# A change to a kernel

A Trainium2 kernel in raw Bass. Each change is traced through the code before it is run; then its result is given, and at the end why.

## The inputs

From the reference program:

~~~python
D_MODEL = 1024
BATCH = 1
SEQ = 256
DEPTH = 2
HEAD_DIM = 64
HGRN_WIDTH = D_MODEL // 4
HGRN_HEADS = HGRN_WIDTH // HEAD_DIM
HGRN_KEY_DIM = HEAD_DIM
HGRN_VAL_DIM = HEAD_DIM
HGRN_KEY_WIDTH = HGRN_HEADS * HGRN_KEY_DIM
HGRN_CHUNK = 64
ATTN_WIDTH = 3 * D_MODEL // 8
ATTN_HEADS = ATTN_WIDTH // HEAD_DIM
DILATED_PAIRS = ((128, 1), (512, 4), (2048, 16))
ATTN_BLOCK = 128
NUM_BUCKETS = 32
MAX_DISTANCE = 2048
SSM_WIDTH = D_MODEL - HGRN_WIDTH - ATTN_WIDTH
SSM_HEADS = SSM_WIDTH // HEAD_DIM
SSM_GROUPS = 2
SSM_STATE = 128
SSM_CONV = 4
SSM_CHUNK = 64
SSM_CONV_CH = SSM_WIDTH + 2 * SSM_GROUPS * SSM_STATE
MIX_WIDTH = HGRN_WIDTH + ATTN_WIDTH + SSM_WIDTH
IN_SIZES = (HGRN_KEY_WIDTH, HGRN_KEY_WIDTH, HGRN_WIDTH, HGRN_WIDTH, ATTN_WIDTH, ATTN_WIDTH, ATTN_WIDTH, SSM_WIDTH, SSM_CONV_CH, SSM_HEADS)
IN_COLS = 2 * HGRN_KEY_WIDTH + 2 * HGRN_WIDTH + 3 * ATTN_WIDTH + SSM_WIDTH + SSM_CONV_CH + SSM_HEADS
PEER_HEADS = 8
PEER_NKEYS = 128
PEER_DKEY = 128
def setup_inputs(seed=0):
    out = dict(first_inputs(seed))
    for name, value in second_inputs(seed + 1).items():
        if name != "x":
            out[name + "_2"] = value
    return out
def setup_inputs(seed=0):
    import zlib
    import numpy as np
    out = dict(_drawn_inputs(seed))
    spreads = {}
    factors = {'hgrn_norm_w': 5.056,
     'q_norm_w': 8.0,
     'k_norm_w': 8.0,
     'rel_bias': 2.783,
     'ssm_d': 4.402,
     'ffn_norm_w': 8.0,
     'ret_gn_2': 8.0,
     'sg_ln_2': 8.0,
     'norm_xa_2': 8.0,
     'norm_mem_2': 8.0,
     'norm_ffn_2': 3.745,
     'final_norm_2': 2.852}
    for name, (base, spread) in spreads.items():
        noise = np.random.default_rng([zlib.crc32(name.encode()), seed]).standard_normal(out[name].shape)
        drawn = base * np.exp(spread * noise) if base else spread * noise
        out[name] = jnp.asarray(drawn.astype(out[name].dtype))
    for name, factor in factors.items():
        out[name] = (out[name] * factor).astype(out[name].dtype)
    return out
~~~

## The kernel

This version passes the check below. Parts that the changes do not touch are left out, as marked.

~~~python
from collections import defaultdict
from contextlib import ExitStack, contextmanager
import numpy as np
import concourse.bass as bass
from concourse import mybir
ALU = mybir.AluOpType
ACT = mybir.ActivationFunctionType
AX = mybir.AxisListType
F32 = mybir.dt.float32
F32R = mybir.dt.float32r
U32 = mybir.dt.uint32
P = 128
T = 256
D = 1024
TT = T // P
KD = D // P
DEPTH = 2
# ... lines 18 to 20 left out
HEAD = 64
HG_HEADS, AT_HEADS, SS_HEADS = 4, 6, 6
HG_W, AT_W, SS_W = HG_HEADS * HEAD, AT_HEADS * HEAD, SS_HEADS * HEAD
GROUPS = 2
CONV_CH = SS_W + 2 * GROUPS * 128
CONV_TILES = CONV_CH // P
# ... lines 27 to 60 left out
HYBRID_BLOCKS = [
# ... lines 62 to 118 left out
CHUNKS = second_chunks()
# ... lines 120 to 138 left out
N_PHASE_CONST = max(N_HYBRID_CONST, N_SECOND_CONST)
class Steps:
    def __init__(self, before=None):
        self.known = before
        self.marks, self.per, self.turns, self.semaphores = {}, {}, {}, {}
class Program:
# ... lines 145 to 147 left out
    def count(self, name=None, stream=None):
        counted = stream or self.own_name
        self.counts[counted] += 1
        if name:
            name = self.named(name)
            assert name not in self.steps.marks, name
            self.steps.marks[name] = (counted, [(loop, base[counted]) for loop, _, base in self.path],
                                      self.counts[counted])
        return self.steps.semaphores[counted], 16 if stream else 1
# ... lines 157 to 185 left out
        mine = {name: i for name, i, _ in self.path}
# ... lines 187 to 203 left out
    def at(self, name, back=0):
        if self.steps.known is None:
            return self.steps.semaphores["dma_start"], 1
        marks = self.steps.known.marks
        if self.named(name) in marks:
            return self.value(*marks[self.named(name)], back)
        last = [f"{name}@hybrid{DEPTH - 1}"]
        return self.value(*marks[next(k for k in (name, *last) if k in marks)], back)
    def mine(self, lag=0):
        loops = [(loop, base[self.own_name]) for loop, _, base in self.path]
        return self.value(self.own_name, loops, self.counts[self.own_name] - lag)
# ... lines 215 to 239 left out
        at = 2 * (T + P) + REL + n * P
# ... lines 241 to 244 left out
        at = h * (T + P)
# ... lines 246 to 248 left out
    at = 4 * (T + P)
# ... lines 250 to 255 left out
def build(nc, dram, out, steps):
    ctx = ExitStack()
    with ctx:
# ... lines 259 to 263 left out
        X = sb("x_res", [P, TT, D])
        with nc.sbuf_tensor("h_t", [P, KD, T], F32) as HT:
            pass
        HT_LO = sb("h_t_lo", [P, KD, T], F32R)
        with nc.sbuf_tensor("ring_lo", [P, RAW_SLOTS, CHUNK_SIZE], F32R) as RAW_LO:
# ... lines 269 to 271 left out
        COMMON = sb("common_sb", [P, N_COMMON])
        with nc.sbuf_tensor("hot_second0", [P, GROUP, 2, P], F32R) as HOT2_EVEN:
            pass
        with nc.sbuf_tensor("h_t_expert", [P, KD, T], F32R) as HT_EXPERT:
            pass
        PHASE = sb("phase_sb", [P, max(N_PHASE_CONST, KD * T)])
        HPAR = sb("hybrid_params", [P, N_HYBRID])
        LB = sb("lower", [P, 16])
        STAT = sb("stat", [P, 128])
        with nc.sbuf_tensor("one_hot", [P, 3072], F32) as ONE:
            pass
        with nc.sbuf_tensor("hot_first", [P, 2, GROUP, P], F32R) as HOT1, \
                nc.sbuf_tensor("hot_mask", [P, GROUP, P], F32) as MASK:
            pass
        with nc.sbuf_tensor("out_hi", [P, OUT_SLOTS, D], F32R) as OUT_HI:
# ... lines 287 to 293 left out
        with nc.sbuf_tensor("out_lo", [P, OUT_SLOTS, D], F32R) as OUT_LO:
# ... lines 295 to 297 left out
        with nc.sbuf_tensor("arena", [P, 32768], F32) as ARENA:
# ... lines 299 to 311 left out
        with nc.sbuf_tensor("held_lo", [P, HELD, 512], F32R) as HELD_LO:
            pass
        DOWN_HI, DOWN_LO = sb("down_hi", [P, 2, 2 * D], F32R), sb("down_lo", [P, 2, 2 * D], F32R)
        UP_HI, UP_LO = sb("up_hi", [P, 2, 2 * D], F32R), sb("up_lo", [P, 2, 2 * D], F32R)
        with nc.sbuf_tensor("hk_t", [P, 2, T], F32) as HK, nc.sbuf_tensor("gate_parts", [P, T, 2], F32R) as PARTS, \
                nc.sbuf_tensor("late_b", [P, 2, GROUP * 64], F32) as LATE_B:
            pass
        with nc.sbuf_tensor("held_hi", [P, HELD_SLOTS, 512], F32R) as HELD_HI:
            pass
        HT_HI = sb("h_t_hi", [P, KD, T], F32R)
        PS = ctx.enter_context(nc.psum_tensor("ps", [P, 8, 512], F32))
        IDENT, FLIP = COMMON[:, 0:P], COMMON[:, P:2 * P]
# ... lines 324 to 335 left out
        def split(ap, pattern, **sizes):
            return ap.rearrange(pattern, **sizes)
        (SCR_,), after_scr = carve(0, TT * D)
        SCR = split(SCR_, "p (t d) -> p t d", t=TT)
        (HQ, FS, HV, KEY, QKN, U, XB, XC), score_at = carve(
            after_scr, 2 * T, 2 * T, TT * HG_W, 2 * T, TT * 768, TT * 1792, CONV_TILES * (T + 3), CONV_TILES * T)
        HQ, FS, KEY = (split(a, "p (c t) -> p c t", c=2) for a in (HQ, FS, KEY))
        HV, QKN, U = (split(a, "p (t n) -> p t n", t=TT) for a in (HV, QKN, U))
# ... lines 344 to 349 stand in the diff
        W128, W64 = (split(a, "p (c n s) -> p c n s", c=2, s=CHUNK) for a in decayed[0:2])
        LOGF = decayed[0]
        DECAYED = {span: decayed[2 + n] for n, span in enumerate(SPANS)}
        (MIX, BIAS, DT, DC, CD, HANK, QKT, SUM, RISE, GRAM, CROSS, RESET, DIAGONAL, ROOT), _ = carve(
            mix_at, TT * D, AT_HEADS * (T + P), 6 * T, T, TT * 64, AT_HEADS * T, 6 * T, 2 * T, 2 * T, 4 * T, 2 * T, 2 * T,
            TT * P, T)
        MIX = split(MIX, "p (t d) -> p t d", t=TT)
        DT = split(DT, "p (k t) -> p k t", k=6)
# ... lines 358 to 365 stand in the diff
        SQUARES = BIAS[:, 0:TT * SS_W].rearrange("p (t n) -> p t n", t=TT)
        (PQ, SC, SC2, CAND, EQ, TOPV, TOPI, TOPF, BESTI, KI, KF_, BESTV, OFF), end = carve(
# ... lines 368 to 370 left out
        PQ = split(PQ, "p (h t) -> p h t", h=PEER_HEADS)
        SC = split(SC, "p (t c n) -> p t c n", t=TT, c=HC)
        CAND, CAND2 = (split(a, "p (h n) -> p h n", h=PEER_HEADS) for a in (CAND, SC2))
# ... lines 374 to 397 left out
        QKVG, ZG, GT, QKR, R, VN, YC = (split(a, "p (t n) -> p t n", t=TT) for a in (QKVG, ZG, GT, QKR, R, VN, YC))
# ... lines 399 to 406 left out
        def hpar(name, a=0, b=None):
            o, n = HYBRID_PARAMS[name]
            return HPAR[:, o + a:o + (n if b is None else b)]
# ... lines 410 to 412 left out
        def weight_block(sp, blocks, tag, l, j):
            name, k0, k, c0, w = blocks[j]
            if j >= 2:
                sp.e.wait_ge(*sp.at(f"{tag}{j - 2}_mm"))
            for half in range(2):
                kk = k // 2
                first = half * kk
# ... lines 420 to 434 left out
        def split_block(sp, l, j, n):
# ... lines 436 to 438 left out
            name, _, _, c0, w = HYBRID_BLOCKS[j]
# ... lines 440 to 443 left out
        def front_high(a, *chunks):
            for j, n in chunks:
                g = FRONT.index((j, n))
                a.e.wait_ge(*a.at(f"h{j}c{n}_in"))
                if g >= FRONT_SLOTS:
                    a.e.wait_ge(*a.at("h{}c{}_mm".format(*FRONT[g - FRONT_SLOTS])))
                a.e.activation(front_hi(j, n), front_raw(j, n, RAW), ACT.Copy).then_inc(*a.count(f"h{j}c{n}_hi"))
# ... lines 451 to 455 left out
        def front_chunk(pe, j, n, tag, x, free=()):
# ... lines 457 to 462 left out
            last = KD // k - 1
# ... lines 464 to 482 left out
        def peer_block(sp, which, b, slot, l, name=None):
# ... lines 484 to 534 left out
        def enter_high(a, s, half):
            for t in range(TT):
                o = (slice(None), slice(4 * half, 4 * half + 4), slice(t * P, (t + 1) * P))
                a.e.wait_ge(*a.at(f"m{t}{half}@in{s}"))
                a.e.activation(HT_HI[o], HT[o], ACT.Copy).then_inc(*a.count(f"h{t}{half}@in{s}"))
# ... lines 540 to 585 left out
        def block_pieces(block):
            _, _, _, c0, w = block
# ... lines 588 to 608 left out
        def hybrid_pool(p):
            for l in p.layers("hybrid", DEPTH):
                p.e.wait_ge(*p.at("hybrid_start"))
                p.e.wait_ge(*p.mine())
                p.e.tensor_tensor(LB[:, 15:16], COMMON[:, 0:1], COMMON[:, 0:1], ALU.add).then_inc(*p.count())
                p.e.wait_ge(*p.at("bias_out"))
                p.e.dma_start(HANK, bass.AP(tensor=bias_rows.tensor, offset=0,
                                            ap=[[1, P], [REL, AT_HEADS], [1, T]])) \
                    .then_inc(*p.count("hank_in", "dma_bias_in"))
# ... lines 618 to 624 left out
                p.e.tensor_tensor(LB[:, 15:16], COMMON[:, 0:1], COMMON[:, 0:1], ALU.add).then_inc(*p.count())
# ... lines 626 to 631 left out
        def hybrid_scalar(a, l):
# ... lines 633 to 635 left out
            if l == 0:
                a.e.wait_ge(*a.at("bias_mm@in0"))
                a.e.activation(ONE[0:AT_HEADS, 0:REL], PS[0:AT_HEADS, 3, 0:REL], ACT.Copy).then_inc(*a.count("bias_sb@in0"))
# ... lines 639 to 649 left out
            front_high(a, (0, 3), (1, 0), (1, 1), (2, 0), (2, 1))
            if l == 0:
                a.e.wait_ge(*a.at("lower_off"))
# ... lines 653 to 659 stand in the diff
            for t in range(TT):
                a.e.activation(HV[:, t, :], PS[:, 2 + t, 0:HG_W], ACT.Copy, scale=STAT[:, 54 + t:55 + t]) \
                    .then_inc(*a.count("h1_ev" if t else None))
            front_high(a, (2, 2), (2, 3))
# ... lines 664 to 666 left out
            a.e.activation(W64, W64, ACT.Exp, scale=-1.0).then_inc(*a.count("decay64"))
# ... lines 668 to 673 left out
            def tokens_out(j):
                _, _, _, c0, w = HYBRID_BLOCKS[j]
                a.e.wait_ge(*a.at(f"h{j}_mm"))
                for t in range(TT):
                    a.e.activation(U[:, t, c0 - 768:c0 - 768 + w], PS[:, 2 * (j % 2) + t, 0:w], ACT.Copy,
                                   scale=STAT[:, 54 + t:55 + t]) \
# ... lines 680 to 687 left out
            a.e.activation(grams[0:CHUNK, :, :, CHUNK:P],
                           PS[0:CHUNK, 4:6, 0:T].rearrange("p i (n t) -> p i n t", t=CHUNK), ACT.Copy) \
                .then_inc(*a.count("merge64"))
            front_high(a, (3, 2), (3, 3))
            front_high(a, (4, 0), (4, 1))
            a.e.wait_ge(*a.at("gram32"))
            for s in (0, 64):
                a.e.activation(grams[s:s + 32, :, :, s + 32:s + 64],
# ... lines 696 to 707 stand in the diff
            for c in range(CONV_TILES):
                a.e.activation(XC[:, c, :], XC[:, c, :], ACT.Silu, bias=hpar("conv_b", c, c + 1)) \
# ... lines 710 to 712 left out
            a.e.activation(FS.rearrange("p c t -> p (c t)").rearrange("p (t n) -> p t n", t=TT),
                           U[:, :, 0:HG_W], ACT.Silu).then_inc(*a.count("g_silu"))
            a.e.wait_ge(*a.at("dec"))
# ... lines 716 to 726 stand in the diff
                for t, s in ((0, SCORE0), (1, SCORE1)):
                    c = t * AT_HEADS + h
                    a.e.activation(s[:, h, :], s[:, h, :], ACT.Exp, bias=STAT[:, c:c + 1],
                                   accum_out=STAT[:, 12 + c:13 + c]) \
                        .then_inc(*a.count(f"at_exp{h}" if t else None))
            for n in range(5):
                a.e.wait_ge(*a.at(f"pt{n}"))
                w = min(4, 18 - 4 * n) * P
                a.e.activation(PT.rearrange("p h k t -> p (h k t)")[:, n * 512:n * 512 + w], PS[:, PROB_BANKS[n], 0:w],
                               ACT.Copy).then_inc(*a.count(f"pt{n}_ev"))
# ... lines 737 to 739 left out
            a.e.activation(SZ, U[:, :, 1408:1792], ACT.Silu).then_inc(*a.count("z_silu"))
# ... lines 741 to 755 left out
            for j in (10, 11):
                a.e.wait_ge(*a.at(f"h{j}_mm"))
                for b in range(2):
                    h = 4 * (j - 10) + 2 * b
                    a.e.activation(PQ[:, h:h + 2, :].rearrange("p h t -> p (h t)"), PS[:, 2 * (j % 2) + b, :],
                                   ACT.Copy).then_inc(*a.count(f"h{j}_ev" if b else None))
            for t in range(TT):
                a.e.wait_ge(*a.at(f"key_mm{t}"))
                for b in range(4):
                    to = SC[:, t, :, :].rearrange("p (h c) n -> p h c n", c=2)[:, 4 * (b % 2):4 * (b % 2) + 4, b // 2, :]
# ... lines 766 to 770 left out
            for b in range(LEAD):
                act_out(b)
                if b in (2, 8):
                    t = int(b == 8)
                    a.e.wait_ge(*a.at(f"key_numbers{t}"))
                    for c in range(2):
                        half = HALF_KEYS[:, c, :, :].rearrange("p (h k) i -> p h k i", h=PEER_HEADS)
                        a.e.activation(half, TOPF.rearrange("p (h c) k -> p h c k", c=2)[:, :, c, 0::2].unsqueeze(2).broadcast_to(
                            [P, PEER_HEADS, TOPK, TOPK // 2]), ACT.Copy).then_inc(*a.count(f"half_keys{t}" if c else None))
# ... lines 780 to 782 left out
            def hot_high(n):
# ... lines 784 to 786 left out
                for j in range(GROUP):
                    at = n * GROUP + j
                    a.e.activation(HOT2[n % 2][:, j, 0, :], MASK[:, j, :], ACT.Copy,
                                   scale=PARTS[:, at, 0:1].bitcast(F32)) \
                        .then_inc(*a.count(f"hot_high{n}" if j == GROUP - 1 else None))
            def gates_high(s):
# ... lines 793 to 795 left out
                a.e.activation(early_gates(s), gate_sums(s, 0, 0), ACT.Copy).then_inc(*a.count())
                a.e.activation(late_of(s), gate_sums(s, 0, 1), ACT.Copy).then_inc(*a.count(f"high{s}"))
# ... lines 798 to 814 left out
            def high(which, slot, name):
                to = DOWN_HI if which == "down" else UP_HI
                a.e.activation(to[:, slot, :], raw(which, slot), ACT.Copy).then_inc(*a.count(name))
            def up_high(b, j):
# ... lines 819 to 823 left out
                a.e.activation(OUT_HI[:, out_slot(b, j), :], up_raw(b, j), ACT.Copy).then_inc(*a.count(f"up_hi{b}{j}"))
            for b in range(HELD):
# ... lines 826 to 828 left out
                if b + 1 in SPLIT:
# ... lines 830 to 833 left out
                    a.e.activation(held_slot(b + 1), act_of(b + 1), ACT.Copy).then_inc(*a.count(f"held_hi{b + 1}"))
                    up_high(b + 1, 1)
                if b == HELD - 10:
                    a.e.activation(HT_EXPERT[:, :, :], HT[:, :, :], ACT.Copy).then_inc(*a.count("ht_hi"))
# ... lines 838 to 847 left out
            def coef_high(b, name):
                a.e.activation(COEF_HI[:, b, :], GELU[:, b, :], ACT.Copy).then_inc(*a.count(name))
# ... lines 850 to 887 left out
        def hybrid_tensor(pe, l):
            if l == 0:
# ... lines 890 to 892 left out
                pe.e.matmul(PS[0:AT_HEADS, 3, 0:REL], STAT[0:BUCKETS, 0:AT_HEADS], PHASE[0:BUCKETS, 0:REL], start=True,
# ... lines 894 to 897 left out
            enter_turn(pe, l, 1, 1)
            for j, n in FRONT[1:6]:
# ... lines 900 to 911 stand in the diff
            def head_pairs():
# ... lines 913 to 921 left out
            def level(span, bank, free):
                pe.e.wait_ge(*pe.at(f"w{span}"))
                w = DECAYED[span].rearrange("p (c t) -> p c t", c=2)
# ... lines 925 to 931 stand in the diff
                                start=True, stop=True)
# ... lines 933 to 963 left out
            m.then_inc(*pe.count("hg_out"))
# ... lines 965 to 967 left out
            pe.e.wait_ge(*pe.at("hg_read"))
# ... lines 969 to 1008 left out
            m.then_inc(*pe.count("qk_t"))
            piece(6, 2)
            pe.e.wait_ge(*pe.at("qkt"))
# ... lines 1012 to 1026 stand in the diff
                h, k = divmod(n, 3)
                src = SCORE0[:, h, :] if k == 0 else SCORE1[:, h, (k - 1) * P:k * P]
# ... lines 1029 to 1084 left out
            def act_quarter(b, q):
# ... lines 1086 to 1088 left out
                j, first = divmod(q, 2)
# ... lines 1090 to 1192 left out
        def lower_bounds(v):
            off = LB[:, 6:10].rearrange("p (l c) -> p l c", l=DEPTH)
            v.e.wait_ge(*v.at("lower_exp"))
            v.e.tensor_tensor(LB[:, 0:2], LB[:, 6:8], LB[:, 8:10], ALU.add).then_inc(*v.count())
            v.e.wait_ge(*v.mine())
            v.e.reciprocal(LB[:, 0:2], LB[:, 0:2]).then_inc(*v.count())
# ... lines 1199 to 1202 left out
            v.e.tensor_tensor(LB[:, 10:12], LB[:, 6:8], LB[:, 6:8], ALU.subtract).then_inc(*v.count())
            v.e.tensor_tensor(LB[:, 12:14], LB[:, 6:8], LB[:, 8:10], ALU.add).then_inc(*v.count())
            v.e.wait_ge(*v.mine())
            v.e.tensor_tensor(LB[:, 12:14], LB[:, 12:14], LB[:, 6:8], ALU.subtract).then_inc(*v.count())
            v.e.wait_ge(*v.at("bias_mm@in0"))
        def hybrid_vector(v, l):
# ... lines 1209 to 1227 left out
            enter_low(v, l, 1, 0)
            if l:
# ... lines 1230 to 1235 stand in the diff
            if l == 0:
                front_low(v, (0, 2))
# ... lines 1238 to 1241 left out
            v.e.wait_ge(*v.at(f"rows@in{l}"))
            v.e.tensor_copy(ROOT, PS[:, 4, 0:T]).then_inc(*v.count(f"root@in{l}"))
# ... lines 1244 to 1249 stand in the diff
            v.e.tensor_tensor(FS, PS[:, 1, :].rearrange("p (c t) -> p c t", c=2), rows, ALU.mult) \
# ... lines 1251 to 1273 stand in the diff
            chunks = [a.rearrange("p (n s) -> p n s", s=CHUNK) for a in (SUM, LOGF)]
            v.e.tensor_tensor_scan(SUM, RESET, LOGF, 0.0, ALU.mult, ALU.add) \
                .then_inc(*v.count("sum"))
            v.e.wait_ge(*v.mine())
            def fall(span, to):
                n = T // span
                b = SUM.rearrange("p (n s) -> p n s", n=n)
                v.e.tensor_tensor(to, b, b[:, :, span - 1:span].broadcast_to([P, n, 2 * span]), ALU.subtract) \
                    .then_inc(*v.count(f"fall{span}"))
            v.e.tensor_tensor(W64.rearrange("p c n s -> p (c n) s"), chunks[0],
                              chunks[0][:, :, CHUNK - 1:CHUNK].broadcast_to([P, 8, CHUNK]), ALU.subtract) \
                .then_inc(*v.count("fall64"))
# ... lines 1286 to 1300 stand in the diff
            v.e.tensor_tensor(W128[:, :, 1, :], W64[:, :, 1, :], k4[:, :, 1, :], ALU.mult).then_inc(*v.count())
            v.e.tensor_tensor(W128[:, :, 2, :], rise[:, :, 2, :], q4[:, :, 2, :], ALU.mult).then_inc(*v.count())
# ... lines 1303 to 1321 left out
            def merge(n, span):
# ... lines 1323 to 1327 left out
                v.e.tensor_copy(LB[:, 14:15], COMMON[:, 0:1]).then_inc(*v.count())
                v.e.copy_predicated(grams, mask.bitcast(U32).unsqueeze(1).broadcast_to([P, 8, P]),
                                    PS[:, bank:bank + 2, :].rearrange("p i (n t) -> p (i n) t", t=P)) \
                    .then_inc(*v.count(f"merge{span}"))
# ... lines 1332 to 1341 stand in the diff
                conv(k, tiles, name)
            def gated_sums(t):
# ... lines 1344 to 1346 left out
            def group_squares(t):
# ... lines 1348 to 1352 left out
                v.e.tensor_reduce(STAT[:, 16 + 2 * t:18 + 2 * t], SQUARES[:, t, :].rearrange("p (g n) -> p g n", g=GROUPS),
                                  AX.X, ALU.add).then_inc(*v.count())
            early, late = (0, 1, 2, 3), (4, 5, 6)
# ... lines 1356 to 1359 left out
            for b in range(2):
                v.e.tensor_tensor(XB[:, 2 * b:2 * b + 2, 3:T + 3], PS[:, b, :].rearrange("p (c t) -> p c t", c=2), rows,
# ... lines 1362 to 1368 stand in the diff
            merge(3, MASKED[3])
            front_low(v, (4, 1))
            conv_step(2, early)
# ... lines 1372 to 1378 left out
            v.e.tensor_tensor(XB[:, 6, 3:T + 3], PS[:, 3, 0:T], ROOT, ALU.mult).then_inc(*v.count("h3_ev"))
            v.e.wait_ge(*v.mine())
            z, neg, soft, cum = (DT[0:SS_HEADS, k, :] for k in (1, 2, 3, 4))
            v.e.tensor_scalar(z, DT[0:SS_HEADS, 0, :], hpar("dt_bias")[0:SS_HEADS], None, ALU.add) \
                .then_inc(*v.count())
            v.e.wait_ge(*v.mine())
            v.e.scalar_tensor_tensor(neg, z, -1.0, z, ALU.mult, ALU.min).then_inc(*v.count("dt_neg"))
# ... lines 1386 to 1397 stand in the diff
            v.e.tensor_scalar(soft, neg, STAT[0:SS_HEADS, 56:57], -1.0, ALU.mult, ALU.mult).then_inc(*v.count())
            v.e.wait_ge(*v.mine())
            v.e.tensor_tensor_scan(cum, DT[0:SS_HEADS, 5, :], soft, 0.0, ALU.mult, ALU.add).then_inc(*v.count())
            v.e.wait_ge(*v.mine())
            v.e.tensor_copy(DC[0:SS_HEADS, :], cum).then_inc(*v.count())
            v.e.tensor_copy(DC[32:32 + SS_HEADS, :], neg).then_inc(*v.count("dc"))
# ... lines 1404 to 1410 stand in the diff
            v.e.wait_ge(*v.mine())
            v.e.wait_ge(*v.at("cum_rows"))
            mask = PHASE[:, T + P:2 * (T + P)]
# ... lines 1414 to 1422 left out
            for t in range(TT):
                x = PS[:, t, 0:SS_W].rearrange("p (h d) -> p h d", d=HEAD)
                v.e.tensor_tensor(XDT[:, t, :].rearrange("p (h d) -> p h d", d=HEAD), x,
# ... lines 1426 to 1431 stand in the diff
            v.e.tensor_scalar(STAT[:, 112:120], STAT[:, 112:120], 1.0 / HEAD, EPS, ALU.mult, ALU.add).then_inc(*v.count("hg_ms"))
            v.e.wait_ge(*v.at("dec_exp"))
            v.e.wait_ge(*v.at("bc"))
            for g in range(GROUPS):
                d = DEC[:, 3 * g:3 * g + 3, :]
# ... lines 1437 to 1450 stand in the diff
                                  U[:, t, 256:1024].rearrange("p (n d) -> p n d", d=HEAD),
                                  bc(STAT[:, 88 + 12 * t:100 + 12 * t], HEAD), ALU.mult) \
# ... lines 1453 to 1458 left out
            v.e.tensor_tensor(o.rearrange("p (n v) -> p n v", v=HEAD), o.rearrange("p (n v) -> p n v", v=HEAD),
                              bc(STAT[:, 120:128], HEAD), ALU.mult).then_inc(*v.count())
            v.e.wait_ge(*v.mine())
            v.e.wait_ge(*v.at("g_silu"))
# ... lines 1463 to 1482 stand in the diff
            v.e.wait_ge(*v.at("at_scores0"))
# ... lines 1484 to 1490 stand in the diff
            v.e.wait_ge(*v.at("at_exp5"))
# ... lines 1492 to 1494 left out
            for t in range(TT):
                v.e.tensor_tensor(MIX[:, t, HG_W:HG_W + AT_W].rearrange("p (h d) -> p h d", d=HEAD),
                                  PS[:, 5 + t, 0:AT_W].rearrange("p (h d) -> p h d", d=HEAD),
# ... lines 1498 to 1625 left out
        def add_to_x(v, tag, blocks, js):
            for j in js:
                c0 = blocks[j][3]
# ... lines 1629 to 1633 left out
        def top_keys(v, t):
            S = SC[:, t, :, :]
            v.e.wait_ge(*v.at(f"key_ev{t}"))
            def best(scores, spare, values, index, n):
                v.e.wait_ge(*v.mine())
                v.e.tensor_copy(LB[:, 14:15], COMMON[:, 0:1]).then_inc(*v.count())
# ... lines 1640 to 1642 left out
                v.e.tensor_copy(LB[:, 14:15], COMMON[:, 0:1]).then_inc(*v.count())
# ... lines 1644 to 1648 left out
                v.e.tensor_copy(LB[:, 14:15], COMMON[:, 0:1]).then_inc(*v.count())
# ... lines 1650 to 1652 left out
                v.e.tensor_copy(LB[:, 14:15], COMMON[:, 0:1]).then_inc(*v.count())
# ... lines 1654 to 1702 left out
            v.e.tensor_copy(LB[:, 14:15], COMMON[:, 0:1]).then_inc(*v.count())
            for c in range(2):
                v.e.copy_predicated(
# ... lines 1706 to 1708 left out
                    topf[:, :, c, 1::2].unsqueeze(2).broadcast_to([P, PEER_HEADS, TOPK, TOPK // 2])).then_inc(*v.count())
            for n, w in ((1, 4), (2, 2)):
                step = TOPK // 2 // w
                v.e.wait_ge(*v.mine())
                v.e.tensor_copy(LB[:, 14:15], COMMON[:, 0:1]).then_inc(*v.count())
# ... lines 1714 to 1720 left out
            v.e.tensor_copy(LB[:, 14:15], COMMON[:, 0:1]).then_inc(*v.count())
# ... lines 1722 to 1750 left out
        def load_chunk(sp, g):
            _, src, l, k0, k, c0, w = CHUNKS[g]
# ... lines 1753 to 1759 left out
        def split_scalar(a, g):
# ... lines 1761 to 1763 left out
            a.e.activation(W_HI[:, g % HI_SLOTS, :], RAW[:, g % RAW_SLOTS, :], ACT.Copy).then_inc(*a.count(f"c{g}_hi"))
# ... lines 1765 to 1770 left out
        def norm_squares(a, tag, ready, only=None, to=SCR):
            if not only:
                root_table(a)
            for t, half in PIECES:
                if only not in (None, half):
                    continue
                a.e.wait_ge(*a.at(ready[2 * half + t]))
# ... lines 1778 to 1804 left out
        def mix_turn(pe, half, ready):
            pe.e.wait_ge(*pe.at(ready))
# ... lines 1807 to 1826 left out
        def low_piece(v, tag, t, half, to=HT_LO):
# ... lines 1828 to 1831 left out
        def norm_low(v, tag, banks, weight, to=HT_LO):
# ... lines 1833 to 1840 left out
        def add_half(v, name, bank, half, last, first=None):
            for t in range(TT):
                v.e.wait_ge(*v.at(first if first and t == 0 else last))
# ... lines 1844 to 1857 left out
        def second_pool(p):
# ... lines 1859 to 1862 left out
            def after(name):
                p.e.wait_ge(*p.at(name))
                p.e.wait_ge(*p.mine())
                p.e.tensor_tensor(LB[:, 15:16], COMMON[:, 0:1], COMMON[:, 0:1], ALU.add).then_inc(*p.count())
# ... lines 1867 to 1884 left out
        def second_scalar(a):
# ... lines 1886 to 1891 left out
            def out_of_bank(to, bank, name, func=ACT.Copy, scale=1.0):
                a.e.activation(to, PS[:, bank, :], func, scale=scale).then_inc(*a.count(name))
# ... lines 1894 to 1908 left out
            for l in range(DEPTH):
# ... lines 1910 to 1945 left out
                for j in MIXED:
# ... lines 1947 to 1972 left out
                    to, c0, func = ((QKVG, 0, ACT.Copy) if j == 6 else (QKVG, 512, ACT.Copy) if j == 7 else
# ... lines 1974 to 2004 left out
                def softmax_exp(h):
                    a.e.wait_ge(*a.at(f"xm{l}{h}"))
                    for t in range(TT):
                        c = 2 * h + t
                        a.e.activation(SX[:, h, t, :], PS[:, 4 + h, t * T:(t + 1) * T], ACT.Exp,
                                       bias=STAT[:, 8 + c:9 + c], scale=1.0 / 16, accum_out=STAT[:, 16 + c:17 + c]) \
# ... lines 2011 to 2317 left out
        def second_vector(v):
# ... lines 2319 to 2370 left out
            for l in range(DEPTH):
# ... lines 2372 to 2455 left out
                for t in range(TT):
                    to = QKR[:, t, :].rearrange("p (g c n) -> p g c n", g=8, c=2)
# ... lines 2458 to 2723 left out
def layouts(i):
# ... lines 2725 to 2735 left out
    parts = {
# ... lines 2737 to 2739 left out
        "q_norm": columns(np.tile(i["q_norm_w"], (1, 2))), "k_norm": columns(np.tile(i["k_norm_w"], (1, 2))),
# ... lines 2741 to 2770 left out
~~~

## The check

Each version is built for the chip and then run in the instruction-level simulator with its race detector on. The run must end, and the outputs must be finite and agree with the reference within bounds. A version can fail by a data race, a semaphore race, a deadlock, NaN or inf, wrong values, a read of memory that it has not written, or a refusal by the build. The simulator fills memory that was never written with NaN and refuses most reads of bytes that still belong to an earlier tile. The race detector takes semaphore waits and drains, with what follows from them, as order. Queue order serves between TensorE's matmuls and transposes, except in the row-tile case below; on another engine it does not order a compute instruction's write after an earlier compute instruction's read, whatever the distance. It also counts as data races, when nothing orders them, two engines on one PSUM bank and 32-partition quadrant, reads included; two matmuls from different row tiles of one tiling mode into one bank and quadrant; and two Pool instructions in which different Q7 cores both read or both write the same 16 partitions, the cores being counted from each operand's start partition. A wait on an engine's compute instruction covers its earlier compute instructions. Most reads of SBUF or PSUM bytes last written under another tensor's name are refused, padding included.

## Change 1, to the kernel above

~~~diff
--- before.py
+++ after.py
@@ -344,6 +344,8 @@
         XB, XC = (split(a, "p (c t) -> p c t", c=CONV_TILES) for a in (XB, XC))
         (SCORE, PT, XDT, XSK, SZ), mix_at = carve(score_at, AT_HEADS * (T + P), AT_HEADS * 3 * P, *[TT * SS_W] * 3)
         PT = split(PT, "p (h k t) -> p h k t", h=AT_HEADS, k=3)
+        QKSQ = score_at + AT_HEADS * (T + P)
+        QKSQ = ARENA[:, QKSQ:QKSQ + 1536]
         XDT, XSK, SZ = (split(a, "p (t n) -> p t n", t=TT) for a in (XDT, XSK, SZ))
         decayed, end = carve(score_at + AT_HEADS * (T + P), *[2 * T] * 8)
         assert end <= mix_at
@@ -358,8 +360,8 @@
         CD = split(CD, "p (t n) -> p t n", t=TT)
         HANK = split(HANK, "p (h i) -> p h i", h=AT_HEADS)
         QKT = split(QKT, "p (c t) -> p c t", c=6)
-        SCORE1, BIAS1 = (split(a[:, 0:AT_HEADS * T], "p (h s) -> p h s", h=AT_HEADS) for a in (SCORE, BIAS))
-        SCORE0, BIAS0 = (split(a[:, AT_HEADS * T:], "p (h s) -> p h s", h=AT_HEADS) for a in (SCORE, BIAS))
+        SCORE1 = split(SCORE[:, 0:AT_HEADS * T], "p (h s) -> p h s", h=AT_HEADS)
+        SCORE0 = split(SCORE[:, AT_HEADS * T:], "p (h s) -> p h s", h=AT_HEADS)
         falls = mix_at + TT * D + AT_HEADS * (T + P) + 6 * T + T + TT * 64 + AT_HEADS * T + 6 * T
         (DECAYS,), _ = carve(falls, SS_HEADS * (T + P))
         DEC = split(DECAYS, "p (h s) -> p h s", h=SS_HEADS)
@@ -653,7 +655,14 @@
                 a.e.activation(LB[:, 6:10], LB[:, 6:10], ACT.Exp).then_inc(*a.count("lower_exp"))
             a.e.wait_ge(*a.at("forget_in"))
             a.e.activation(FS.rearrange("p c t -> p (c t)"), FS.rearrange("p c t -> p (c t)"), ACT.Sigmoid) \
-                .then_inc(*a.count("forget_gate"))
+                .then_inc(*a.count())
+            a.e.wait_ge(*a.at("range"))
+            a.e.wait_ge(*a.mine())
+            for c in range(2):
+                a.e.activation(FS[:, c, :], FS[:, c, :], ACT.Identity, bias=STAT[:, c:c + 1], scale=STAT[:, 2 + c:3 + c]) \
+                    .then_inc(*a.count("forget_gate" if c else None))
+            a.e.wait_ge(*a.mine())
+            a.e.activation(KEY, FS, ACT.Identity, bias=1.0, scale=-1.0).then_inc(*a.count("key"))
             a.e.wait_ge(*a.at("forget"))
             a.e.activation(LOGF, LOGF, ACT.Ln).then_inc(*a.count("log_forget"))
             a.e.wait_ge(*a.at("h1_mm"))
@@ -696,12 +705,22 @@
                                PS[s:s + 32, 6:8, :].rearrange("p i (n t) -> p i n t", t=P)[:, :, :, s + 32:s + 64],
                                ACT.Copy).then_inc(*a.count("merge32" if s else None))
             front_high(a, (4, 2), (4, 3))
+            def taps(first, last, ready):
+                a.e.wait_ge(*a.at(ready))
+                for c in range(first, last):
+                    a.e.activation(XC[:, c, :], XB[:, c, 0:T], ACT.Copy, scale=hpar("conv_w", c, c + 1)) \
+                        .then_inc(*a.count(f"tap{c}"))
+            taps(0, 4, "h2_ev")
             front_high(a, (5, 0), (5, 1))
+            taps(4, CONV_TILES, "h3_ev")
             a.e.wait_ge(*a.at("dt_neg"))
             a.e.activation(DT[0:SS_HEADS, 3, :], DT[0:SS_HEADS, 2, :], ACT.Exp).then_inc(*a.count())
             a.e.activation(STAT[0:SS_HEADS, 56:57], hpar("a_log")[0:SS_HEADS], ACT.Exp).then_inc(*a.count())
             a.e.wait_ge(*a.mine())
             a.e.activation(DT[0:SS_HEADS, 3, :], DT[0:SS_HEADS, 3, :], ACT.Ln, bias=1.0).then_inc(*a.count("dt_log"))
+            a.e.wait_ge(*a.at("hg_out"))
+            a.e.activation(SCORE[:, 0:512], PS[:, 4, :], ACT.Copy).then_inc(*a.count())
+            a.e.activation(SCORE[:, 512:1024], PS[:, 4, :], ACT.Square).then_inc(*a.count("hg_read"))
             tokens_out(4)
             front_high(a, (5, 2), (5, 3))
             a.e.wait_ge(*a.at("conv"))
@@ -716,11 +735,20 @@
             a.e.activation(DECAYS, DECAYS, ACT.Exp).then_inc(*a.count("dec_exp"))
             front_high(a, (6, 0), (6, 1))
             tokens_out(5)
+            a.e.wait_ge(*a.mine())
+            a.e.activation(QKSQ.rearrange("p (t n) -> p t n", t=TT), U[:, :, 256:1024], ACT.Square).then_inc(*a.count("qk_sq"))
             a.e.wait_ge(*a.at("hg_ms"))
             a.e.activation(STAT[:, 120:128], STAT[:, 112:120], ACT.Sqrt).then_inc(*a.count("hg_sd"))
             a.e.wait_ge(*a.at("qk_ms"))
             a.e.activation(STAT[:, 88:112], STAT[:, 64:88], ACT.Sqrt).then_inc(*a.count("qk_sd"))
-            front_high(a, (6, 2), (6, 3), (7, 0), (7, 1))
+            front_high(a, (6, 2), (6, 3))
+            a.e.wait_ge(*a.at("q_scale"))
+            a.e.wait_ge(*a.at("qk_t"))
+            for c0, c1, w in ((0, 2, STAT[:, 57:58]), (2, 3, STAT[:, 57:58]), (3, 4, hpar("k_norm")), (4, 6, hpar("k_norm"))):
+                a.e.activation(QKT[:, c0:c1, :].rearrange("p c t -> p (c t)"),
+                               PS[:, 5 + c0 // 2, (c0 % 2) * T:(c0 % 2) * T + (c1 - c0) * T], ACT.Copy, scale=w) \
+                    .then_inc(*a.count("qkt" if c1 == 6 else None))
+            front_high(a, (7, 0), (7, 1))
             tokens_out(6)
             a.e.wait_ge(*a.at("at_max"))
             for h in range(AT_HEADS):
@@ -900,12 +928,6 @@
                 if (j, n) == (0, 3):
                     root_rows(pe, l, DIAGONAL)
                 front_chunk(pe, j, n, f"@in{l}", (HT_HI, HT_LO), ["bias_sb@in0"] if l == 0 and j == 1 else ())
-            pe.e.wait_ge(*pe.at(f"root@in{l}"))
-            pe.e.wait_ge(*pe.at("hank_in"))
-            for h in range(AT_HEADS):
-                m = pe.e.matmul(PS[:, 4 + h // 2, (h % 2) * T:(h % 2 + 1) * T], FLIP, HANK[:, h, :], start=True,
-                                stop=True)
-            m.then_inc(*pe.count("flip"))
             def piece(j, n):
                 free = [f"h{j - 2}_ev"] + (["ss_read"] if j == 6 else [])
                 front_chunk(pe, j, n, f"@in{l}", (HT_HI, HT_LO), free if n == 0 else ())
@@ -925,7 +947,7 @@
                 gram(f"gram{span}", w, w, bank, free)
             piece(2, 0)
             piece(2, 1)
-            pe.e.wait_ge(*pe.at("bias_ev"))
+            pe.e.wait_ge(*pe.at(f"root@in{l}"))
             pe.e.wait_ge(*pe.at("w128"))
             for h, r, c in head_pairs():
                 m = pe.e.matmul(PS[:, 6 + h % 2, c * P:(c + 1) * P], W128[r:r + 64, c, 0:2, :], W128[r:r + 64, c, 2:4, :],
@@ -1012,15 +1034,18 @@
             def heads():
                 return [(h, QKT[64 * (h % 2):64 * (h % 2) + 64, h // 2, :],
                          QKT[64 * (h % 2):64 * (h % 2) + 64, 3 + h // 2, :]) for h in range(AT_HEADS)]
+            pe.e.wait_ge(*pe.at("hank_in"))
             for h, q, k in heads():
-                m = pe.e.matmul(PS[:, 4 + 2 * (h % 2) + h // 4, (h // 2 % 2) * T:(h // 2 % 2 + 1) * T], q[:, P:T], k,
-                                start=True, stop=True)
+                to = PS[:, 4 + 2 * (h % 2) + h // 4, (h // 2 % 2) * T:(h // 2 % 2 + 1) * T]
+                pe.e.matmul(to, q[:, P:T], k, start=True, stop=False)
+                m = pe.e.matmul(to, FLIP, HANK[:, h, :], start=False, stop=True)
             m.then_inc(*pe.count("at_scores1"))
             piece(6, 3)
             pe.e.wait_ge(*pe.at("at_read1"))
             for h, q, k in heads():
-                m = pe.e.matmul(PS[:, 4 + 2 * (h % 2), (h // 2) * P:(h // 2 + 1) * P], q[:, 0:P], k[:, 0:P], start=True,
-                                stop=True)
+                to = PS[:, 4 + 2 * (h % 2), (h // 2) * P:(h // 2 + 1) * P]
+                pe.e.matmul(to, q[:, 0:P], k[:, 0:P], start=True, stop=False)
+                m = pe.e.matmul(to, FLIP, HANK[:, h, P:T], start=False, stop=True)
             m.then_inc(*pe.count("at_scores0"))
             piece(7, 0)
             for n in range(18):
@@ -1230,6 +1255,7 @@
                 enter_add(v, l, 0, 1)
                 enter_add(v, l, 1, 1)
             v.e.memset(XB[:, :, 0:3], 0.0).then_inc(*v.count("hybrid_start"))
+            v.e.tensor_scalar(STAT[:, 57:58], hpar("q_norm"), HEAD ** -0.5, None, ALU.mult).then_inc(*v.count("q_scale"))
             front_low(v, *([(0, 2)] if l else [(0, 0), (0, 1)]))
             enter_scaled(v, l, weight, 0, 1)
             enter_scaled(v, l, weight, 1, 1)
@@ -1244,6 +1270,9 @@
             front_low(v, (1, 1), (2, 0), (2, 1))
             if l == 0:
                 lower_bounds(v)
+            v.e.tensor_copy(STAT[:, 0:2], LB[:, l * 2 + 10:l * 2 + 12]).then_inc(*v.count())
+            v.e.wait_ge(*v.mine())
+            v.e.tensor_scalar(STAT[:, 2:4], STAT[:, 0:2], -1.0, 1.0, ALU.mult, ALU.add).then_inc(*v.count("range"))
             rows = ROOT.unsqueeze(1).broadcast_to([P, 2, T])
             v.e.wait_ge(*v.at("h0_mm"))
             v.e.wait_ge(*v.mine())
@@ -1251,23 +1280,14 @@
                 .then_inc(*v.count("forget_in"))
             v.e.scalar_tensor_tensor(HQ, PS[:, 0, :].rearrange("p (c t) -> p c t", c=2), HEAD ** -0.5, rows, ALU.mult,
                                      ALU.mult).then_inc(*v.count("h0_ev"))
-            v.e.tensor_copy(STAT[:, 0:2], LB[:, l * 2 + 10:l * 2 + 12]).then_inc(*v.count())
-            v.e.wait_ge(*v.mine())
-            v.e.tensor_scalar(STAT[:, 2:4], STAT[:, 0:2], -1.0, 1.0, ALU.mult, ALU.add).then_inc(*v.count())
-            v.e.wait_ge(*v.mine())
             v.e.wait_ge(*v.at("forget_gate"))
-            for c in range(2):
-                v.e.tensor_scalar(FS[:, c, :], FS[:, c, :], STAT[:, 2 + c:3 + c], STAT[:, c:c + 1], ALU.mult,
-                                  ALU.add).then_inc(*v.count())
-            v.e.wait_ge(*v.mine())
             v.e.tensor_scalar(LOGF, FS.rearrange("p c t -> p (c t)"), TINY, None, ALU.max).then_inc(*v.count("forget"))
-            v.e.tensor_scalar(KEY, FS, -1.0, 1.0, ALU.mult, ALU.add).then_inc(*v.count())
             w = DECAYED[1].rearrange("p (n i) -> p n i", i=2)
             late = FS.rearrange("p c t -> p (c t)").rearrange("p (n i) -> p n i", i=2)
             flat_q, flat_k = (a.rearrange("p c t -> p (c t)") for a in (HQ, KEY))
             v.e.tensor_tensor(w[:, :, 1], flat_q.rearrange("p (n i) -> p n i", i=2)[:, :, 1], late[:, :, 1], ALU.mult) \
                 .then_inc(*v.count())
-            v.e.wait_ge(*v.mine(1))
+            v.e.wait_ge(*v.at("key"))
             v.e.tensor_copy(w[:, :, 0], flat_k.rearrange("p (n i) -> p n i", i=2)[:, :, 0]).then_inc(*v.count("w1"))
             v.e.wait_ge(*v.at("reset"))
             v.e.wait_ge(*v.at("log_forget"))
@@ -1286,15 +1306,6 @@
             for span in SPANS[:-1]:
                 fall(span, DECAYED[span].rearrange("p (n s) -> p n s", s=2 * span))
             v.e.wait_ge(*v.at("phase_in"))
-            v.e.wait_ge(*v.at("flip"))
-            for b in range(3):
-                v.e.tensor_tensor(BIAS1[:, 2 * b:2 * b + 2, :],
-                                  PS[:, 4 + b, :].rearrange("p (h s) -> p h s", h=2),
-                                  PHASE[:, 0:T].unsqueeze(1).broadcast_to([P, 2, T]), ALU.add).then_inc(*v.count())
-                v.e.tensor_tensor(BIAS0[:, 2 * b:2 * b + 2, :],
-                                  PS[:, 4 + b, :].rearrange("p (h s) -> p h s", h=2)[:, :, P:T],
-                                  PHASE[:, T:T + P].unsqueeze(1).broadcast_to([P, 2, P]), ALU.add) \
-                    .then_inc(*v.count("bias_ev" if b == 2 else None))
             v.e.wait_ge(*v.at("decay64"))
             q4, k4 = (a.rearrange("p c (n s) -> p c n s", s=CHUNK) for a in (HQ, KEY))
             rise = RISE.rearrange("p (c n s) -> p c n s", c=2, s=CHUNK)
@@ -1332,10 +1343,9 @@
             def conv(k, tiles, name=None):
                 for c in tiles:
                     w = hpar("conv_w", k * CONV_TILES + c, k * CONV_TILES + c + 1)
-                    if k == 0:
-                        i = v.e.tensor_scalar(XC[:, c, :], XB[:, c, 0:T], w, None, ALU.mult)
-                    else:
-                        i = v.e.scalar_tensor_tensor(XC[:, c, :], XB[:, c, k:k + T], w, XC[:, c, :], ALU.mult, ALU.add)
+                    if k == 1:
+                        v.e.wait_ge(*v.at(f"tap{c}"))
+                    i = v.e.scalar_tensor_tensor(XC[:, c, :], XB[:, c, k:k + T], w, XC[:, c, :], ALU.mult, ALU.add)
                     i.then_inc(*v.count(name if c == tiles[-1] else None))
             def conv_step(k, tiles, name=None):
                 v.e.wait_ge(*v.mine())
@@ -1362,7 +1372,6 @@
                                   ALU.mult).then_inc(*v.count("h2_ev" if b else None))
             merge(1, MASKED[1])
             front_low(v, (3, 3))
-            conv_step(0, early)
             merge(2, MASKED[2])
             front_low(v, (4, 0))
             conv_step(1, early)
@@ -1386,12 +1395,9 @@
             merge(5, 0)
             front_low(v, (4, 3))
             conv_step(3, early)
-            conv_step(0, late)
             conv_step(1, late)
             front_low(v, (5, 0))
-            v.e.wait_ge(*v.at("hg_out"))
             o, sq = SCORE[:, 0:512], SCORE[:, 512:1024]
-            v.e.tensor_copy(o, PS[:, 4, :]).then_inc(*v.count("hg_read"))
             v.e.wait_ge(*v.at("dt_log"))
             v.e.scalar_tensor_tensor(neg, z, 0.0, soft, ALU.max, ALU.add).then_inc(*v.count())
             v.e.wait_ge(*v.mine())
@@ -1404,7 +1410,6 @@
             conv_step(2, late)
             front_low(v, (5, 1))
             conv_step(3, late, "conv")
-            v.e.tensor_tensor(sq, o, o, ALU.mult).then_inc(*v.count())
             v.e.wait_ge(*v.at("cd_t"))
             v.e.tensor_copy(CD, PS[:, 4, 0:T].rearrange("p (t n) -> p t n", t=TT)[:, :, 0:64]).then_inc(*v.count())
             front_low(v, (5, 2))
@@ -1426,6 +1431,7 @@
                                   bc(CD[:, t, 32:32 + SS_HEADS], HEAD), ALU.mult).then_inc(*v.count())
                 v.e.tensor_tensor(XSK[:, t, :].rearrange("p (h d) -> p h d", d=HEAD), x,
                                   bc(hpar("d_skip"), HEAD), ALU.mult).then_inc(*v.count("xdt" if t else None))
+            v.e.wait_ge(*v.at("hg_read"))
             v.e.tensor_reduce(STAT[:, 112:120], sq.rearrange("p (n v) -> p n v", v=HEAD), AX.X, ALU.add) \
                 .then_inc(*v.count())
             v.e.wait_ge(*v.mine())
@@ -1437,14 +1443,8 @@
                 v.e.tensor_tensor(d, d, PS[:, 4 + 3 * g, 0:T + P].unsqueeze(1).broadcast_to([P, 3, T + P]),
                                   ALU.mult).then_inc(*v.count("dec_bc" if g else None))
             front_low(v, (6, 0), (6, 1))
-            v.e.wait_ge(*v.at("h5_ev"))
-            v.e.wait_ge(*v.mine())
-            qsq = PT.rearrange("p h k t -> p (h k t)")[:, 0:1536]
-            v.e.tensor_tensor(qsq.rearrange("p (t n) -> p t n", t=TT), U[:, :, 256:1024], U[:, :, 256:1024],
-                              ALU.mult).then_inc(*v.count())
-            v.e.wait_ge(*v.mine())
-            v.e.tensor_reduce(STAT[:, 64:88], qsq.rearrange("p (n d) -> p n d", d=HEAD), AX.X,
-                              ALU.add).then_inc(*v.count())
+            v.e.wait_ge(*v.at("qk_sq"))
+            v.e.tensor_reduce(STAT[:, 64:88], QKSQ.rearrange("p (n d) -> p n d", d=HEAD), AX.X, ALU.add).then_inc(*v.count())
             rstd("qk", 24, HEAD, 64, 88)
             for t in range(TT):
                 v.e.tensor_tensor(QKN[:, t, :].rearrange("p (n d) -> p n d", d=HEAD),
@@ -1463,20 +1463,14 @@
             v.e.tensor_tensor(MIX[:, :, 0:HG_W], o.rearrange("p (t n) -> p t n", t=TT),
                               FS.rearrange("p c t -> p (c t)").rearrange("p (t n) -> p t n", t=TT), ALU.mult) \
                 .then_inc(*v.count())
-            v.e.wait_ge(*v.at("qk_t"))
-            for c0, c1, w in ((0, 2, "q_norm"), (2, 3, "q_norm"), (3, 4, "k_norm"), (4, 6, "k_norm")):
-                v.e.tensor_scalar(QKT[:, c0:c1, :].rearrange("p c t -> p (c t)"),
-                                  PS[:, 5 + c0 // 2, (c0 % 2) * T:(c0 % 2) * T + (c1 - c0) * T],
-                                  hpar(w), HEAD ** -0.5 if w == "q_norm" else 1.0, ALU.mult, ALU.mult) \
-                    .then_inc(*v.count("qkt" if c1 == 6 else None))
             front_low(v, (6, 2), (6, 3))
             v.e.wait_ge(*v.mine())
             v.e.wait_ge(*v.at("at_scores1"))
             for odd in range(2):
                 v.e.tensor_tensor(SCORE1[:, odd:4:2, :],
                                   PS[:, 4 + 2 * odd, :].rearrange("p (h s) -> p h s", h=2),
-                                  BIAS1[:, odd:4:2, :], ALU.add).then_inc(*v.count())
-                v.e.tensor_tensor(SCORE1[:, 4 + odd, :], PS[:, 5 + 2 * odd, 0:T], BIAS1[:, 4 + odd, :],
+                                  PHASE[:, 0:T].unsqueeze(1).broadcast_to([P, 2, T]), ALU.add).then_inc(*v.count())
+                v.e.tensor_tensor(SCORE1[:, 4 + odd, :], PS[:, 5 + 2 * odd, 0:T], PHASE[:, 0:T],
                                   ALU.add).then_inc(*v.count("at_read1" if odd else None))
             v.e.wait_ge(*v.mine())
             v.e.tensor_reduce(STAT[:, 6:12], SCORE1, AX.X, ALU.max, negate=True).then_inc(*v.count())
@@ -1484,7 +1478,7 @@
             for odd in range(2):
                 v.e.tensor_tensor(SCORE0[:, odd:6:2, :],
                                   PS[:, 4 + 2 * odd, 0:3 * P].rearrange("p (h s) -> p h s", h=3),
-                                  BIAS0[:, odd:6:2, :], ALU.add).then_inc(*v.count())
+                                  PHASE[:, T:T + P].unsqueeze(1).broadcast_to([P, 3, P]), ALU.add).then_inc(*v.count())
             v.e.wait_ge(*v.mine())
             v.e.tensor_reduce(STAT[:, 0:6], SCORE0, AX.X, ALU.max, negate=True).then_inc(*v.count("at_max"))
             front_low(v, (7, 0), (7, 1), (8, 0), (8, 1))
~~~

### Trace

1. The hunks in diff order.
 - `QKSQ` is a 1536-column `ARENA` view at the offset of `PT` and `decayed`.
 - `BIAS0`/`BIAS1` go; the `SCORE` views stay.
 - ScalarE takes the forget affine on `FS` (reads STAT 0:4, new name `range`) and the `KEY` write (`key`).
 - ScalarE takes the conv k=0 product (`tap0..6`), the bank 4 evacuation to `SCORE` (`hg_read`), `QKSQ` (`qk_sq`) and `QKT` (banks 5 to 7, `qkt`).
 - TensorE loses the `flip` matmuls and adds FLIP by HANK into both score groups, banks 4 to 7; the `bias_ev` wait becomes `root@in{l}`.
 - VectorE gains `q_scale` (STAT 57) and an earlier STAT 0:4, loses the moved operations with their waits, and adds `PHASE` masks straight onto the scores.

2. `QKSQ`. Who used those bytes? 1536 columns cover `decayed[0..2]` and lie inside `PT` (6*3*128 = 2304), so `XDT` is untouched. ScalarE writes them after its `hg_out` wait, which covers TensorE's earlier reads of the decay tiles. VectorE reads them after `wait_ge(*v.at("qk_sq"))`. `PT` is rewritten by ScalarE after `at_max`, a later VectorE instruction. Closed.

3. STAT 0:4 and `range`. The copy now stands right after `lower_bounds(v)`. Is LB[:, 10:12] settled for l=0? It is written first, then `v.e.wait_ge(*v.mine())` precedes the last LB[:, 12:14] operation, so that wait covers it. TensorE's `bias_mm` read of STAT[0:32, 0:6] is covered by the closing `bias_mm@in0` wait. For l=1 the read is LB[:, 12:14], written a layer before. Closed.

4. The affine on ScalarE. Sigmoid on `FS`, then waits for `range` and `mine()`, then two Identity operations, the second counted as `forget_gate`; `mine()` again before `KEY`. These have legal operands: [P,1] scale and bias. `KEY` is read on VectorE after `wait_ge(*v.at("key"))`. Closed for `FS` and `KEY`.

5. The waits that left VectorE with this block. The old sequence was: `FS` product (`forget_in`), `HQ` (`h0_ev`), STAT copy, `v.mine()`, STAT scalar, `v.mine()`, `forget_gate`, two affine operations, `v.mine()`. Those `v.mine()` waits also covered the write of `HQ`. What covers it now? The printed order is:
 - (a) `tensor_tensor(FS, ...)`, counted as `forget_in`;
 - (b) `scalar_tensor_tensor(HQ, PS[:, 0, :]...)`, counted as `h0_ev`;
 - (c) `wait_ge(*v.at("forget_gate"))`;
 - (d) `tensor_scalar(LOGF, FS, TINY)`;
 - (e) `tensor_tensor(w[:, :, 1], flat_q[:, :, 1], late[:, :, 1])`, where `flat_q` is `HQ`.
 No `v.mine()` stands between (b) and (e).

6. Can (c) bring the order across? ScalarE reaches `forget_gate` after `forget_in` and `range`. If (a) is VectorE count n, (b) is n+1; `forget_in` needs n and `range` needs less. ScalarE can therefore raise `forget_gate` with (b) unfinished as far as any semaphore says. ScalarE waits on `h0_ev` in no printed line of that stretch. TensorE's use of `h0_ev` to free bank 0 does not feed `forget_gate` either.

7. Does the single operation (d) between them make it safe? The Trainium skill's VectorE page states that the drain does not make a same-engine read after write safe and that AWS's compiler treats it as needing a semaphore. The page says an intervening operation removed the stale reads in its measurement, which is silicon timing; the check takes semaphore waits and drains as order. The old code shows the same need at the same distance: `KEY` written, one operation, then `wait_ge(*v.mine(1))` before the read. Here (e) reads `HQ` in all 128 partitions, odd columns, in both layers, with nothing ordering it after (b). This is a race on every schedule.

8. Taps. `h2_ev` covers the XB pads and tiles 0..3; `h3_ev` covers 4..6. VectorE waits for `tap{c}` at k=1, c = 0, then 3, then 6. ScalarE reaches `tap0` after `gram32` and `front_high` of (4,2), (4,3); the slot waits rest on left-out lines, so a cycle can be neither shown nor excluded fully there.

9. `hg_read` on ScalarE. Bank 4 is read by ScalarE after `hg_out`, and TensorE waits for `hg_read` before reuse. Could `hg_out` need `front_high(5,2)`, now behind it? The old VectorE issued `front_low(5,1)` only after its `hg_out` wait, so no piece past (5,0) stood before it. No cycle.

10. Scores. Head 0 goes to bank 4 columns 0:256: start=True, then FLIP with start=False; head 2 starts later in the same bank. The skill's PSUM page says a first matmul clears the written bits of the whole bank over its quadrants, but head 0's group is already complete, so nothing is lost. Odd heads use banks 6 and 7. The HANK columns P:T match the old `BIAS0`. HANK is not covered by `DECAYS`, which begins after `QKT`. Values hold.

11. `qkt` on ScalarE. TensorE then writes banks 4 to 7. VectorE's `dec_bc` reads banks 4 and 7 before `qk_ms`, which ScalarE waited for; the chain holds. `q_scale` reads HPAR; the wait for its load lies in left-out lines.

12. Weighing. The one definite fault is step 7: the `HQ` write and its read in the span-1 product, whose order went with the removed `v.mine()` waits. It needs no particular schedule and comes early in layer 0. The possible `tap0` cycle of step 8 is unproven and later. The forecast is that the race detector reports a data race on `HQ`.

Verdict before the run: it fails with a data race (chance of passing: 8 in 100).

### Result

The version failed with a data race.

~~~text
RaceCondition: Single-core race (core 0)
READ(arena) without proper synchronization with prior op WRITE(arena) which is DVE instruction #37, but this READ is only synchronized with DVE instructions through #36.
Prior Instruction I-18965 : DVE TensorScalarPtr out=[dt.float32@arena_set+2048:[[32768, 128], [1, 512]]] in=[dt.float32@ps_set:[[4096, 128], [1, 512]], 0.125, dt.float32@arena_set+32405:[[32768, 128], [0, 2], [1, 256]]] op0=AluOpType.mult reverse0=False op1=AluOpType.mult reverse1=False apply_transpose=False is_tensor_scalar_addr=False is_scalar_tensor_tensor=True is_tensor_tensor_scan=False negate_second_output=False  update:S[vector]++1
Current Instruction I-18968 : DVE TensorTensor out=[dt.float32@arena_set+18710:[[32768, 128], [2, 256]]] in=[dt.float32@arena_set+2049:[[32768, 128], [2, 256]], dt.float32@arena_set+2561:[[32768, 128], [2, 256]]] op=AluOpType.mult  update:S[vector]++1
~~~

## Trying a fix

Steps 5 to 7 found it: DVE #37 is the `HQ` write at arena+2048, I-18968 reads it from arena+2049, and `forget_gate` orders only through #36, `forget_in`. A VectorE wait covering `h0_ev` must precede the product; beside `forget_gate` one suffices.

~~~diff
--- before.py
+++ after.py
@@ -1281,4 +1281,5 @@
             v.e.scalar_tensor_tensor(HQ, PS[:, 0, :].rearrange("p (c t) -> p c t", c=2), HEAD ** -0.5, rows, ALU.mult,
                                      ALU.mult).then_inc(*v.count("h0_ev"))
+            v.e.wait_ge(*v.mine())
             v.e.wait_ge(*v.at("forget_gate"))
             v.e.tensor_scalar(LOGF, FS.rearrange("p c t -> p (c t)"), TINY, None, ALU.max).then_inc(*v.count("forget"))
~~~

At the new wait the latest VectorE count is `h0_ev`, so the `HQ` write is complete before the span-1 product in both layers. The wait needs only VectorE's own earlier instruction and adds no count or cycle. `KEY`, `FS` and STAT 0:4 have their own waits. What remains is a later fault that the early stop hid: the `tap0` position behind `gram32`, or ordering that rested on removed waits near left-out lines. Chance of passing: 73 in 100.

The patched version passed the check.

The run confirms that `wait_ge(*v.mine())` before `forget_gate` ends the race on `HQ` and that no second fault stood behind it; the patched version was not run on a chip. The patch cures the fault for the check. It keeps the whole change and gives up only the freedom of the `LOGF` operation to start before `HQ` is complete. `wait_ge(*v.mine(1))` directly before the product would leave that freedom; no run tested it.

## Why change 1 failed

The deciding rule comes from the check: only semaphore waits and drains, with what follows from them, order two VectorE instructions. Before the change, the `v.mine()` waits of the STAT and affine operations stood between the `HQ` write and the product and covered that write.

The Trainium skill's VectorE page reports one intervening operation as enough in its trn2 measurements. `LOGF` is such an operation, so a chip is likely unharmed.

On a chip. Only the checker objects to this; by the code and the pages no harm to the result on a chip follows (not run).

On a chip. Only the checker objects to this; by the code and the pages no harm to the result on a chip follows (not run).

The trace in hindsight. The forecast of a data race on `HQ` was right, and steps 5 and 6 decided it. Step 8 is false in one point: the wait for `tap{c}` at k=1 stands inside `for c in tiles`, so VectorE waits for every tap from 0 to 6, not only for 0, 3 and 6. The verdict does not rest on it.

The possible `tap0` cycle of step 8 rested on left-out slot waits. The patched version keeps the taps where the change put them and passes, so that doubt is settled in the simulator. The load of HPAR before `q_scale` in step 11 rested on left-out lines too, and is settled the same way.

To carry over. When work moves from VectorE to another engine, list every earlier write or read that the removed `mine()` waits covered and that a later instruction still has to follow. Check that some remaining wait ahead of that later instruction, made by its own engine on a count of the same engine or of another, reaches each of them. Here `forget_gate` reached `forget_in` but not the `HQ` write one count later.
